# A change to a kernel

A Trainium2 kernel in raw Bass. Each change is traced through the code before it is run; then its result is given, and at the end why.

## The inputs

From the reference program:

~~~python
D_MODEL = 1024
BATCH = 1
SEQ = 256
DEPTH = 2
N_EVEN = (DEPTH + 1) // 2
N_ODD = DEPTH // 2
NORM_EPS = 1e-6
D_FF = 2816
CONV_WIDTH = D_MODEL // 2
CONV_GROUPS = 8
CONV_TAPS = 3
RWKV_WIDTH = D_MODEL - CONV_WIDTH
RWKV_HEAD = 64
RWKV_HEADS = RWKV_WIDTH // RWKV_HEAD
DECAY_RANK = 32
ICLR_RANK = 32
GATE_RANK = 96
RWKV_GN_EPS = 64e-5
RWKV_SHIFT_COLS = 3 * RWKV_WIDTH + DECAY_RANK + ICLR_RANK + GATE_RANK
EVEN_IN = 3 * CONV_WIDTH + RWKV_SHIFT_COLS
_RWKV_SPLITS = (RWKV_WIDTH, 2 * RWKV_WIDTH, 3 * RWKV_WIDTH,
                3 * RWKV_WIDTH + DECAY_RANK, 3 * RWKV_WIDTH + DECAY_RANK + ICLR_RANK)
MLA_HEADS = 8
Q_RANK = 384
KV_RANK = 256
NOPE_DIM = 128
ROPE_DIM = 64
V_DIM = 128
QK_DIM = NOPE_DIM + ROPE_DIM
ODD_IN = Q_RANK + KV_RANK + ROPE_DIM
ROPE_THETA = 10000.0
Q_BLOCK = 128
ATTN_SCALE = QK_DIM ** -0.5
DEPTH_2 = 1
CHUNK = 64
D_CONV = 512
CONV_WIDTH_2 = 31
N_HEADS = 8
HEAD_DIM = 64
D_ATTN = N_HEADS * HEAD_DIM
D_MIX = D_CONV + D_ATTN
EPS = 1e-6
def setup_inputs(seed=0):
    out = dict(first_inputs(seed))
    for name, value in second_inputs(seed + 1).items():
        if name != "x":
            out[name + "_2"] = value
    return out
def setup_inputs(seed=0):
    import zlib
    import numpy as np
    out = dict(_drawn_inputs(seed))
    spreads = {}
    factors = {'rwkv_w_up': 3.009,
     'rwkv_k_k': 4.663,
     'rwkv_k_a': 7.826,
     'rwkv_ln_w': 8.0,
     'rwkv_ln_b': 5.745,
     'mla_q_a_norm': 8.0,
     'mla_kv_a_norm': 8.0,
     'mla_q_norm': 8.0,
     'mla_k_norm': 8.0,
     'ffn1_norm_2': 3.399,
     'conv_b_2': 3.432,
     'conv_ln_b_2': 7.648,
     'out_norm_conv_2': 12.328,
     'ffn2_norm_2': 4.72,
     'mix_norm_2': 3.93,
     'conv_ln_g_2': 4.027,
     'out_norm_attn_2': 8.0}
    for name, (base, spread) in spreads.items():
        noise = np.random.default_rng([zlib.crc32(name.encode()), seed]).standard_normal(out[name].shape)
        drawn = base * np.exp(spread * noise) if base else spread * noise
        out[name] = __import__('jax').numpy.asarray(drawn.astype(out[name].dtype))
    for name, factor in factors.items():
        out[name] = (out[name] * factor).astype(out[name].dtype)
    return out
~~~

## The kernel

This version passes the check below. Parts that the changes do not touch are left out, as marked.

~~~python
from contextlib import ExitStack
import numpy as np
import concourse.bass as bass
from concourse import mybir
F32 = mybir.dt.float32
F32R = mybir.dt.float32r
I32 = mybir.dt.int32
ALU = mybir.AluOpType
ACT = mybir.ActivationFunctionType
X = mybir.AxisListType.X
P = 128
T = 256
D = 1024
KD = D // P
# ... lines 15 to 26 left out
LOG_W = float(np.exp(-0.5))
# ... lines 28 to 42 left out
    def done(self, instruction, name):
        self.finished += 1
        assert self.value[name] == self.finished, (name, self.value[name], self.finished)
        instruction.then_inc(self.sem, 1)
LEVELS = (2, 4, 8, 16, 32)
CONST_COLS = {}
# ... lines 49 to 84 left out
PARAM_COLS = {}
# ... lines 86 to 123 left out
def blocks(w, cols=P):
# ... lines 125 to 129 left out
def weight_units(a):
# ... lines 131 to 141 left out
    def ffn(gate, up, down):
# ... lines 143 to 199 left out
def build(nc, units_gu, units_dn, x_in, positions, constants, params, low_rank, final_gain, out, stages=STAGES):
    first_pair, n_units = [], 0
# ... lines 202 to 205 left out
    with ExitStack() as ctx:
# ... lines 207 to 215 left out
        h_hi, h_lo = sb("h_hi", [P, KD, T], F32R), sb("h_lo", [P, KD, T], F32R)
        silu = sb("silu", [P, 2, T])
# ... lines 218 to 232 left out
        banks = ctx.enter_context(nc.psum_tensor("banks", [P, 8, 512], F32))
        def const(name, n=P):
            return cst[0:n, CONST_COLS[name]]
        def pcol(name, i=0, n=P, at=0):
            c = PARAM_COLS[name].start + i
            return par[at:at + n, c:c + 1]
# ... lines 239 to 263 left out
        def landed(eng, sems, pair, p):
            eng.wait_ge(sems[p], 16 * (pair + 1))
# ... lines 266 to 268 left out
        def hi_gu(act, pair, p):
            landed(act, gu_landed, pair, p)
            count(act, gu_used, 2 * pair + p - 1)
            nc.scalar.copy(gu_hi[:, p, :], raw_gu[:, p, :]).then_inc(gu_hi_ready, 1)
        def hi_dn(act, pair, p, n=DN):
# ... lines 274 to 276 left out
        def lo_gu(dve, pair, p):
            dve.wait_ge(gu_hi_ready, 2 * pair + p + 1)
            nc.vector.tensor_tensor(gu_lo[:, p, :], raw_gu[:, p, :], gu_hi[:, p, :].bitcast(F32),
                                    ALU.subtract).then_inc(gu_lo_ready, 1)
        def lo_dn(dve, pair, p, n=DN):
            dve.wait_ge(dn_hi_ready, 2 * pair + p + 1)
            count(dve, dn_lo_ready, 2 * pair + p)
            nc.vector.tensor_tensor(dn_lo[:, p, 0:n], raw_dn[:, p, 0:n], dn_hi[:, p, 0:n].bitcast(F32),
                                    ALU.subtract).then_inc(dn_lo_ready, 1)
        def lo_dn_pool(pool, pair, p, n=DN):
            pool.wait_ge(dn_hi_ready, 2 * pair + p + 1)
            count(pool, dn_lo_ready, 2 * pair + p)
            nc.gpsimd.tensor_tensor(dn_lo[:, p, 0:n], raw_dn[:, p, 0:n], dn_hi[:, p, 0:n].bitcast(F32),
                                    ALU.subtract).then_inc(dn_lo_ready, 1)
# ... lines 291 to 301 left out
        def h_hi_act(act, s):
            for b in range(4):
                act.wait_ge(xT_ready, 4 * s + b + 1)
                for i in range(2):
                    k = 2 * b + i
                    ins = nc.scalar.activation(h_hi[:, k, :], banks[:, first_bank(s) + b, i * T:(i + 1) * T], ACT.Copy,
                                               scale=pcol("norms", s * KD + k))
# ... lines 309 to 313 left out
        def squares_act(act, s, t, loaded=False):
            if t == 0 and not loaded:
                nc.scalar.preload_act_table_set("natural_log_exp_and_others")
            if s == 0:
                act.wait_ge(x_loaded[t], 16)
            else:
                act.wait_ge(x_ready, 4 * s - 2 + 2 * t)
            nc.scalar.activation(xn[:, t, :], x[:, t, :], ACT.Square,
                                 accum_out=sumsq[:, t:t + 1]).then_inc(squares_ready, 1)
        def inverse_root_act(act, s):
# ... lines 324 to 327 left out
            nc.scalar.activation(rstd[:, :], rstd[:, :], ACT.Exp, scale=-0.5).then_inc(rstd_ready, 1)
# ... lines 329 to 366 left out
        def add_to_x(dve, s):
            if s + 1 < len(stages) and stages[s] != "ffn":
                lo_gu(dve, first_pair[s + 1], 0)
            if stages[s] == "ffn":
                dve.wait_ge(half_ready, ffn_index(s) + 1)
            elif stages[s] == "fox":
                wait(dve, FX, "act", "rs_conv")
                wait(dve, FX, "dve", ("attn", 3))
            scale = rstd_half if stages[s] == "ffn" else FST["rs_conv"] if stages[s] == "fox" else None
            for t in range(2):
                for c in range(2):
                    if 2 * t + c < 3:
                        dve.wait_ge(quarters_summed, 3 * s + 2 * t + c + 1)
                    else:
                        dve.wait_ge(gu_used if stages[s] == "even" else dn_used, last_unit[s])
                    nc.vector.scalar_tensor_tensor(
                        out=x[:, t, c * 512:(c + 1) * 512], in0=banks[:, (0 if stages[s] == "mla" else 4) + 2 * t + c, :],
                        scalar=1.0 if scale is None else scale[:, t:t + 1],
                        in1=x[:, t, c * 512:(c + 1) * 512], op0=ALU.mult, op1=ALU.add).then_inc(x_ready, 1)
        def ffn_act(act, pair, p, f, ahead):
            hi_dn(act, pair, p)
            act.wait_ge(gate_ready, f + 1)
            nc.scalar.activation(silu[:, p, :], silu[:, p, :], ACT.Silu).then_inc(silu_ready, 1)
            act.wait_ge(act_ready, f + 1)
            nc.scalar.copy(act_hi[:, p, :], act32[:, p, :]).then_inc(act_hi_ready, 1)
            if ahead:
                hi_gu(act, pair + 1, p)
        def ffn_dve(dve, pair, p, f, ahead):
            dve.wait_ge(gu_used, 2 * pair + p + 1)
            nc.vector.tensor_tensor(silu[:, p, :], banks[:, p, 0:T], rstd_row, ALU.mult).then_inc(gate_ready, 1)
            dve.wait_ge(silu_ready, f + 1)
            nc.vector.tensor_tensor(act32[:, p, :], silu[:, p, :], banks[:, p, T:2 * T],
                                    ALU.mult).then_inc(act_ready, 1)
            dve.wait_ge(act_hi_ready, f + 1)
            nc.vector.tensor_tensor(act_lo[:, p, :], act32[:, p, :], act_hi[:, p, :].bitcast(F32),
                                    ALU.subtract).then_inc(act_lo_ready, 1)
            if ahead:
                lo_gu(dve, pair + 1, p)
        def ffn_up(pe, pair, p, f, norm=None):
            if norm == 0:
                pe.wait_ge(first_gate, 2)
            else:
                pe.wait_ge(gu_lo_ready, 2 * pair + p + 1)
            count(pe, act_ready, f - 1)
            for side in range(2):
                if norm == 0 and side == 1:
                    pe.wait_ge(gu_lo_ready, 1)
                for k in range(KD):
                    if norm is not None and side == 0 and k % 2 == 0:
                        pe.wait_ge(h_lo_ready, 4 * norm + k // 2 + 1)
                    w = slice((side * KD + k) * P, (side * KD + k + 1) * P)
                    ins = three_products(banks[:, p, side * T:(side + 1) * T],
                                         (gu_hi[:, p, w], gu_lo[:, p, w]), (h_hi[:, k, :], h_lo[:, k, :]),
                                         k == 0, k == KD - 1)
            ins.then_inc(gu_used, 1)
        def ffn_down(pe, pair, p, f, first, last):
            pe.wait_ge(dn_lo_ready, 2 * pair + p + 1)
            pe.wait_ge(act_lo_ready, f + 1)
            for t in range(2):
                tok = slice(t * P, (t + 1) * P)
                for c in range(2):
                    w = slice(c * 512, (c + 1) * 512)
# ... lines 429 to 433 left out
        def ffn_number(s):
            return FFN_UNITS * sum(k == "ffn" for k in stages[:s])
        HALF = FFN_UNITS // 2
        def ffn_all_act(act, s):
            b, f = first_pair[s], ffn_number(s)
            if s == 0:
                h_hi_act(act, s)
                landed(act, gu_landed, 0, 0)
                nc.scalar.copy(gu_hi[:, 0, UP_HALF], raw_gu[:, 0, UP_HALF]).then_inc(gu_hi_ready, 1)
                hi_gu(act, 0, 1)
                for t in range(2):
                    squares_act(act, s, t)
# ... lines 446 to 454 stand in the diff
                for p in range(early, 2):
                    hi_gu(act, b, p)
            nc.scalar.preload_act_table(ACT.Silu)
            rstd_row_act(act, s)
# ... lines 459 to 467 left out
            ffn_act(act, b + i, 0, f + 2 * i, s + 1 < len(stages))
            ffn_act(act, b + i, 1, f + 2 * i + 1, False)
        def ffn_all_dve(dve, s):
            b, f = first_pair[s], ffn_number(s)
            if s == 0:
# ... lines 473 to 475 left out
                nc.vector.tensor_tensor(gu_lo[:, 0, GATE_HALF], raw_gu[:, 0, GATE_HALF], gu_hi[:, 0, GATE_HALF].bitcast(F32),
                                        ALU.subtract).then_inc(first_gate, 1)
            h_lo_dve(dve, s)
            if s > 0 and stages[s - 1] in ("ffn", "mla", "fox"):
                lo_gu(dve, b, 1)
                rstd_row_dve(dve, s)
            else:
                if s == 0:
                    dve.wait_ge(gu_hi_ready, 1)
                    nc.vector.tensor_tensor(gu_lo[:, 0, UP_HALF], raw_gu[:, 0, UP_HALF], gu_hi[:, 0, UP_HALF].bitcast(F32),
                                            ALU.subtract).then_inc(gu_lo_ready, 1)
# ... lines 487 to 501 left out
            ffn_dve(dve, b + i, 0, f + 2 * i, s + 1 < len(stages))
            ffn_dve(dve, b + i, 1, f + 2 * i + 1, False)
            add_to_x(dve, s)
        def ffn_all_pool(pool, s):
            b = first_pair[s]
# ... lines 507 to 511 left out
        def ffn_all_pe(pe, s):
            b, f = first_pair[s], ffn_number(s)
# ... lines 514 to 524 left out
        def unit(s, u):
            return first_pair[s] + u // 2, u % 2
        def split_act(act, s, u, n=DN):
            if 2 * first_pair[s] + u + 1 < last_unit[s]:
                hi_gu(act, *unit(s, u + 1))
# ... lines 530 to 534 left out
        def gu_weights(pe, s, u):
            pair, p = unit(s, u)
            pe.wait_ge(gu_lo_ready, 2 * pair + p + 1)
            return lambda a, n: (gu_hi[:, p, a:a + n], gu_lo[:, p, a:a + n])
        def dn_weights(pe, s, u):
            pair, p = unit(s, u)
            pe.wait_ge(dn_lo_ready, 2 * pair + p + 1)
# ... lines 542 to 546 left out
        def part_used(eng, s, u, part):
            eng.wait_ge((gu_used, dn_used)[part], 2 * first_pair[s] + u + 1)
# ... lines 549 to 557 left out
        D_AT = ((7, 0), (2, 0), (7, 256))
# ... lines 559 to 612 left out
        def rows64(g):
            return slice(64 * g, 64 * g + 64)
# ... lines 615 to 649 left out
        def even_act(act, s):
# ... lines 651 to 654 left out
            def evac(i):
                after(act, "pe", ("tile", i))
                if i < MIXED:
                    m = 96 if i in LOW_TILES else P
                    ins = nc.scalar.activation(tile_target(i), tile_place(i), ACT.Copy,
                                               scale=omu[0:m, mix_column(i):mix_column(i) + 1])
# ... lines 661 to 689 left out
            nc.scalar.activation(rstd[:, 1:2], rstd[:, 1:2], ACT.Exp, scale=-0.5).then_inc(rstd_ready, 1)
# ... lines 691 to 731 left out
            for name, slot, i, sign in (("e0", E0, 1, -1.0), ("em", EM, 0, 1.0), ("e1", E1, 0, -1.0)):
                done(nc.scalar.activation(c4(slot).rearrange("p j (m t) -> p j m t", m=2), sums[:, i], ACT.Exp,
                                          scale=sign * LOG_W), name)
# ... lines 735 to 817 left out
        def even_dve(dve, s):
            done = EV["dve"].done
            tt, ts, stt = nc.vector.tensor_tensor, nc.vector.tensor_scalar, nc.vector.scalar_tensor_tensor
# ... lines 821 to 823 left out
            cols = lambda name, n: par[:, PARAM_COLS[name].start:PARAM_COLS[name].start + n]
# ... lines 825 to 1029 left out
        def even_pe(pe, s):
            done = EV["pe"].done
            mm = nc.tensor.matmul
# ... lines 1033 to 1186 left out
            for n in range(3):
                m, c = divmod(n, 2)
                for j in range(4):
                    for g in range(2):
                        bank, at = D_AT[n]
# ... lines 1192 to 1262 left out
        def wait(eng, S, who, name):
            eng.wait_ge(S[who].sem, S[who].value[name])
# ... lines 1265 to 1338 left out
            def done(ins, name):
                MS["pool"].done(ins, name)
                pool.wait_ge(MS["pool"].sem, MS["pool"].finished)
# ... lines 1342 to 1430 left out
        def mla_act(act, s):
# ... lines 1432 to 1456 left out
            def hi_c(blocks, bank, at, gain):
                for i, j in enumerate(blocks):
                    ins = nc.scalar.activation(h_hi[:, j, :], banks[:, bank, (at + i) * T:(at + i + 1) * T], ACT.Copy,
                                               scale=gain[i])
# ... lines 1461 to 1480 left out
            def value(g, t):
                mla_there(act, s, ("v", g, t))
                done(nc.scalar.activation(v_mla[:, t, g * 512:(g + 1) * 512], banks[:, 6 + t, :], ACT.Copy,
                                          scale=MST["sig_kv"][:, t:t + 1]), ("v", g, t))
# ... lines 1485 to 1493 left out
            def queries(g, t):
                mla_there(act, s, ("q", g, t))
                wait(act, MS, "dve", ("ss_k", g, t))
                for i in range(2):
                    bank = 4 * g + 2 * t + i
# ... lines 1499 to 1510 left out
            def exponentials(g, i):
                wait(act, MS, "dve", ("shift", g, i))
                for hh in (2 * i, 2 * i + 1):
                    for b, cols in enumerate(BLOCKS_Q):
                        ins = nc.scalar.activation(probs[g][:, hh, cols], banks[:, 4 * g + hh, cols], ACT.Exp,
                                                   bias=softmax_cols(g, "shift")[:, hh, b:b + 1],
                                                   scale=of_heads["rs_q"][:, g, b, hh:hh + 1],
# ... lines 1518 to 1575 left out
        def mla_dve(dve, s):
            tt, ts, stt = nc.vector.tensor_tensor, nc.vector.tensor_scalar, nc.vector.scalar_tensor_tensor
# ... lines 1578 to 1703 left out
        def mla_pe(pe, s):
            done = MS["pe"].done
            mm = nc.tensor.matmul
            tokens = lambda t: slice(t * P, (t + 1) * P)
# ... lines 1708 to 1825 left out
            def attend(g):
                for i in range(2):
                    wait(pe, MS, "dve", ("probs", g, i))
                    for hh in (2 * i, 2 * i + 1):
                        for c in range(3):
                            ins = nc.tensor.transpose(banks[:, 4 * g + hh, c * P:(c + 1) * P],
                                                      probs[g][:, hh, c * P:(c + 1) * P], ident)
                    done(ins, ("probsT", g, i))
                for i in range(2):
                    wait(pe, MS, "act", ("probsT", g, i))
                    for hh in (2 * i, 2 * i + 1):
                        h = 4 * g + hh
                        o = banks[:, 4 * g + 2 * i, hh % 2 * T:(hh % 2 + 1) * T]
                        pt = probsT[g][:, hh, :]
                        mm(o, v_mla[:, 0, h * P:(h + 1) * P], pt[:, 0:T], start=True, stop=False)
                        ins = mm(o[:, P:T], v_mla[:, 1, h * P:(h + 1) * P], pt[:, T:3 * P], start=False, stop=True)
# ... lines 1842 to 1864 left out
        MIX["mla"] = {"pe": mla_pe, "act": mla_act, "dve": mla_dve, "pool": mla_pool, "early": mla_early_pool}
# ... lines 1866 to 1875 left out
        u_pad, acc, k_ch, q_ch, sq_o = (by_block(Fx[n]) for n in ("u_pad", "acc", "kT", "qT", "sq"))
# ... lines 1877 to 1882 left out
        fox_mask, select_r = (act_hi[:, :, :].rearrange("p a t -> p (a t)")[:, c] for c in (slice(0, 3 * P), slice(3 * P, 3 * P + 8)))
        fox_ident, c_rows = (act_lo[:, :, :].rearrange("p a t -> p (a t)")[:, c] for c in (slice(0, P), slice(P, 4 * P)))
        at, FST = 0, {}
        for name, n in (("rstd8", 2), ("z", 16), ("low", 16), ("soft", 16), ("bn", 12), ("mv", 4), ("rs_var", 2), ("rs_attn", 2),
# ... lines 1887 to 1894 left out
        def fox_names():
            halves = lambda name, g: [(name, g, 0), (name, g, 1)]
            pe = [("ag", 0), ("uT", 0), "fT", ("kT", 0), ("kT", 1), "cum", "q", ("qT", 0), ("qT", 1)]
            pe += halves("scores", 0) + [("uT", 1)] + halves("scores", 1)
            pe += halves("probsT", 0) + halves("probsT", 1) + [("o", 0), ("o", 1)]
            pe += [("accT", 0), ("accT", 1), "ss_attn", ("yT", 0), ("yT", 1), "attn_rows", "ss_conv"]
            act = ["rstd8", ("sig", 0), ("uT", 0), "diag", "k", "f", "exp_f", "ln_f", ("kT", 0), ("kT", 1), "c_hi", "q", ("qT", 0),
# ... lines 1902 to 1908 stand in the diff
            score = lambda g, i: [("max", g, i), ("shift", g, i)]
            dve = [("u", 0)] + taps(0, 0, A[3]) + ["z", "nabs", "low"] + taps(0, A[3], A[4]) + ["logf"] + taps(0, A[4], A[5])
# ... lines 1911 to 1917 stand in the diff
            return {"pe": pe, "act": act, "dve": dve, "pool": pool}
        FX = stage_steps("fox", fox_names())
        fox_consts, fox_mask_ready = sem("fox_consts"), sem("fox_mask_ready")
        def fox_there(eng, s, name):
            ends = {"k": (2, 0), "f": (2, 1), ("ag", 1): (5, 0), "v": (6, 1)}
# ... lines 1923 to 1933 left out
        def fox_pool(pool, s):
            pool.wait_ge(fox_consts, 16)
            pool.wait_ge(x_ready, 4 * s)
            nc.gpsimd.tensor_copy(select_r, select)
            nc.gpsimd.tensor_copy(fox_ident, ident)
            nc.gpsimd.tensor_scalar(fox_mask, const("causal"), -1.0e30, None, ALU.max).then_inc(fox_mask_ready, 1)
        def fox_act(act, s):
            done = FX["act"].done
            cp = nc.scalar.copy
            hi_gu(act, *unit(s, 1))
            hi_dn(act, *unit(s, 0))
            nc.scalar.preload_act_table_set("natural_log_exp_and_others")
            h_hi_act(act, s)
            for t in range(2):
                squares_act(act, s, t, loaded=True)
            inverse_root_act(act, s)
            act.wait_ge(rstd_ready, rstds_before(s) + 2)
            done(nc.scalar.activation(FST["rstd8"], rstd[:, :], ACT.Copy, scale=FOX_SCALE), "rstd8")
            hi_dn(act, *unit(s, 1))
            hi_gu(act, *unit(s, 2))
            hi_dn(act, *unit(s, 2), 64)
            def sigmoids(i):
                fox_there(act, s, ("ag", i))
                for t in range(2):
                    ins = nc.scalar.activation(sig[:, t, i * T:(i + 1) * T], banks[:, 4 + 2 * i + t, T:2 * T], ACT.Sigmoid,
                                               scale=rstd[:, t:t + 1])
# ... lines 1960 to 1963 left out
            def tokens_scaled(name, dst, bank, scale):
                fox_there(act, s, name)
                for t in range(2):
                    ins = nc.scalar.activation(dst[:, t, :], banks[:, bank + t, :], ACT.Copy, scale=scale[:, t:t + 1])
                done(ins, name)
            def turned(name, dst, bank):
                for b in range(2):
                    wait(act, FX, "pe", (name, b))
                    done(cp(dst[:, 2 * b:2 * b + 2, :].rearrange("p j t -> p (j t)"), banks[:, bank + b, :]), (name, b))
            def exponentials(g, i):
                wait(act, FX, "dve", ("shift", g, i))
                for hh in (2 * i, 2 * i + 1):
                    for b, cols in enumerate(BLOCKS_Q):
                        ins = nc.scalar.activation(f_probs[g][:, hh, cols], banks[:, hh, cols], ACT.Exp,
                                                   bias=softmax_cols(g, "shift")[:, hh, b:b + 1],
                                                   accum_out=softmax_cols(g, "sum")[:, hh, b:b + 1])
                done(ins, ("exp", g, i))
            def normalized(g, i):
                wait(act, FX, "dve", ("recip", g, i))
                for hh in (2 * i, 2 * i + 1):
                    for b, cols in enumerate(BLOCKS_Q):
                        part = f_probs[g][:, hh, cols]
                        ins = nc.scalar.activation(part, part, ACT.Copy, scale=softmax_cols(g, "max")[:, hh, b:b + 1])
                done(ins, ("probs", g, i))
            def turned_probs(g, i):
                wait(act, FX, "pe", ("probsT", g, i))
                b = probs_bank(g, i)
                done(cp(f_probsT[g][:, 2 * i:2 * i + 2, :], banks[:, b:b + 2, 0:3 * P]), ("probsT", g, i))
            def outputs(g):
# ... lines 1993 to 2002 stand in the diff
                done(nc.scalar.activation(dst, dst, ACT.Exp, scale=-0.5), "rs_" + name)
            sigmoids(0)
            wait(act, FX, "pool", "pads")
            u_turned(0)
            hi_gu(act, *unit(s, 3))
            hi_dn(act, *unit(s, 3))
            for n in range(2 * PE_TAPS):
                tap, j = OWN_TAPS + n // 2, 2 + n % 2
                ins = nc.scalar.activation(tap_diag[:, n, :], ident, ACT.Copy, scale=pcol("long_w", 4 * tap + j))
            done(ins, "diag")
            tokens_scaled("k", k_tok, 6, rstd)
            hi_gu(act, *unit(s, 4))
# ... lines 2015 to 2021 left out
            hi_gu(act, *unit(s, 5))
            turned("kT", k_ch, 0)
            wait(act, FX, "pe", "cum")
            for at, n in ((0, P), (P, 2 * P)):
                ins = nc.scalar.activation(c_rows[:, at:at + n], banks[:, 2, 256:256 + n], ACT.Copy, scale=-1.0)
# ... lines 2027 to 2029 left out
            hi_gu(act, *unit(s, 6))
            turned("qT", q_ch, 2)
# ... lines 2032 to 2038 left out
            hi_gu(act, *unit(s, 7))
            u_turned(1)
            hi_dn(act, *unit(s, 7))
            nc.scalar.preload_act_table_set("natural_log_exp_and_others")
# ... lines 2043 to 2046 left out
            normalized(1, 1)
            turned_probs(0, 1)
            hi_gu(act, *unit(s, 8))
            tokens_scaled("v", v_fox, 4, rstd)
            turned_probs(1, 0)
            turned_probs(1, 1)
# ... lines 2053 to 2058 stand in the diff
            wait(act, FX, "pe", "ss_attn")
            column_roots("attn", banks[:, 7, 0:2], FST["rs_attn"], 1.0 / RW)
            hi_dn(act, *unit(s, 9))
            for b in range(2):
                wait(act, FX, "pe", ("yT", b))
                for i in range(2):
                    j = 2 * b + i
                    ins = nc.scalar.activation(z_ch[:, j, :], banks[:, 6 + b, i * T:(i + 1) * T], ACT.Silu,
                                               scale=pcol("cln_g", j), bias=pcol("cln_b", j))
            done(ins, "silu")
            wait(act, FX, "act", "silu")
# ... lines 2070 to 2075 stand in the diff
            tt, ts, stt = nc.vector.tensor_tensor, nc.vector.tensor_scalar, nc.vector.scalar_tensor_tensor
            done = FX["dve"].done
            h_lo_dve(dve, s)
            lo_dn(dve, *unit(s, 0))
            lo_gu(dve, *unit(s, 1))
            lo_dn(dve, *unit(s, 1))
            lo_gu(dve, *unit(s, 2))
            def gated(i):
                wait(dve, FX, "act", ("sig", i))
                for t in range(2):
                    ins = stt(out=u_tok[:, t, i * T:(i + 1) * T], in0=banks[:, 4 + 2 * i + t, 0:T], scalar=rstd[:, t:t + 1],
                              in1=sig[:, t, i * T:(i + 1) * T], op0=ALU.mult, op1=ALU.mult)
                done(ins, ("u", i))
            def taps(i, first, last):
                for tap in range(first, last):
                    for j in (2 * i, 2 * i + 1):
                        w, src = pcol("long_w", 4 * tap + j), u_pad[:, j, tap:tap + T]
                        if tap == 0:
                            ins = ts(acc[:, j, :], src, w, pcol("long_b", j), ALU.mult, ALU.add)
                        else:
                            wait(dve, FX, "dve", ("tap", tap - 1, j))
                            ins = stt(out=acc[:, j, :], in0=src, scalar=w, in1=acc[:, j, :], op0=ALU.mult, op1=ALU.add)
                        done(ins, ("tap", tap, j))
            def shifts(g, i):
                wait(dve, FX, "pe", ("scores", g, i))
                heads = slice(2 * i, 2 * i + 2)
                for b, cols in enumerate(BLOCKS_Q):
                    ins = nc.vector.reduce_max(softmax_cols(g, "max")[:, heads, b:b + 1],
                                               banks[:, 2 * i:2 * i + 2, cols], X)
                done(ins, ("max", g, i))
                wait(dve, FX, "dve", ("max", g, i))
                done(ts(softmax_cols(g, "shift")[:, heads, :], softmax_cols(g, "max")[:, heads, :], -1.0, None, ALU.mult),
                     ("shift", g, i))
            def reciprocals(g, i):
                wait(dve, FX, "act", ("exp", g, i))
                heads = slice(2 * i, 2 * i + 2)
# ... lines 2112 to 2123 stand in the diff
            wait(dve, FX, "act", ("uT", 0))
            taps(0, 0, A[0])
            lo_gu(dve, *unit(s, 3))
            taps(0, A[0], A[1])
            lo_dn(dve, *unit(s, 3))
            taps(0, A[1], A[2])
            lo_gu(dve, *unit(s, 4))
            taps(0, A[2], A[3])
            wait(dve, FX, "pe", "fT")
            eight = lambda ap, t: ap[:, 8 * t:8 * t + 8]
            for t in range(2):
                ins = stt(out=eight(FST["z"], t), in0=banks[:, 3, 8 * t:8 * t + 8], scalar=rstd[:, t:t + 1],
# ... lines 2136 to 2138 left out
            done(stt(out=FST["soft"], in0=FST["z"], scalar=-1.0, in1=FST["z"], op0=ALU.mult, op1=ALU.min), "nabs")
            done(ts(FST["low"], FST["z"], 0.0, None, ALU.min), "low")
            lo_dn(dve, *unit(s, 4))
            taps(0, A[3], A[4])
            wait(dve, FX, "act", "ln_f")
            twice = lambda ap: ap.rearrange("p (t i c) -> p t i c", t=2, i=1).to_broadcast([P, 2, 2, 8])
            wait(dve, FX, "pool", "pads")
            wait(dve, FX, "dve", "low")
            done(tt(logf.rearrange("p t (i c) -> p t i c", c=8)[:, :, 0:5:4, :], twice(FST["low"]), twice(FST["soft"]),
                    ALU.subtract), "logf")
            lo_gu(dve, *unit(s, 5))
            taps(0, A[4], A[5])
            wait(dve, FX, "act", "c_hi")
            for at, n in ((0, P), (P, 2 * P)):
                ins = stt(out=c_rows[32:40, at:at + n], in0=banks[32:40, 2, 256:256 + n], scalar=-1.0,
                          in1=c_rows[32:40, at:at + n].bitcast(F32), op0=ALU.mult, op1=ALU.subtract)
            done(ins, "c_lo")
            lo_dn(dve, *unit(s, 5))
            taps(0, A[5], A[6])
            lo_gu(dve, *unit(s, 6))
            shifts(0, 0)
            taps(0, A[6], A[7])
            shifts(0, 1)
            taps(0, A[7], A[8])
# ... lines 2163 to 2165 left out
            taps(0, A[8], A[9])
            gated(1)
            taps(0, A[9], A[10])
            wait(dve, FX, "act", ("uT", 1))
            taps(1, 0, B[0])
            shifts(1, 0)
            taps(1, B[0], B[1])
# ... lines 2173 to 2177 left out
            taps(1, B[1], B[2])
            outputs(0)
            taps(1, B[2], B[3])
            outputs(1)
            lo_gu(dve, *unit(s, 8))
            taps(1, B[3], B[4])
# ... lines 2184 to 2189 left out
            wait(dve, FX, "act", "rs_var")
            for t in range(2):
                done(ts(y_tok[:, t, :], banks[:, 4 + t, :], mean_var[:, t, 0:1], FST["rs_var"][:, t:t + 1],
                        ALU.subtract, ALU.mult), ("yn", t))
            lo_dn(dve, *unit(s, 8))
            lo_gu(dve, *unit(s, 9))
            for j in range(4):
                wait(dve, FX, "act", ("hi_conv", j))
                done(stt(out=h_lo[:, j, :], in0=z_ch[:, j, :], scalar=pcol("out_conv", j), in1=h_hi[:, j, :].bitcast(F32),
                         op0=ALU.mult, op1=ALU.subtract), ("lo_conv", j))
            lo_dn(dve, *unit(s, 9))
            wait(dve, FX, "act", "rs_attn")
            wait(dve, FX, "pe", "attn_rows")
            for t in range(2):
                for c in range(2):
                    half = x[:, t, c * 512:(c + 1) * 512]
                    done(stt(out=half, in0=banks[:, 2 * t + c, :], scalar=FST["rs_attn"][:, t:t + 1], in1=half,
                             op0=ALU.mult, op1=ALU.add), ("attn", 2 * t + c))
            add_to_x(dve, s)
        def fox_pe(pe, s):
            done = FX["pe"].done
            mm = nc.tensor.matmul
            tokens = lambda t: slice(t * P, (t + 1) * P)
            gained_pe(pe, s)
            def block(k, t):
                return h_hi[:, k, tokens(t)], h_lo[:, k, tokens(t)]
            def project(bank, ks, w, base, n=512):
                for i, k in enumerate(ks):
                    for t in range(2):
                        ins = three_products(banks[:, bank + t, 0:n], block(k, t), w(base + i * n, n), k == 0, k == KD - 1)
# ... lines 2220 to 2224 left out
            def turn(bank, at, source):
                for t in range(2):
                    ins = nc.tensor.transpose(banks[:, bank, at + t * P:at + (t + 1) * P], source[:, t], ident)
                return ins
            def turn_u(i):
                wait(pe, FX, "dve", ("u", i))
                for jj in range(2):
                    ins = turn(6 * i, jj * T, u_tok[:, :, i * T + jj * P:i * T + (jj + 1) * P])
                done(ins, ("uT", i))
            def turn_heads(name, source, bank):
                wait(pe, FX, "act", name[0])
                for b in range(2):
                    for jj in range(2):
                        ins = turn(bank + b, jj * T, source[:, :, (2 * b + jj) * P:(2 * b + jj + 1) * P])
# ... lines 2239 to 2256 left out
            for t in range(2):
                ins = nc.tensor.transpose(banks[:, 3, 8 * t:8 * t + 8], f_rows[:, tokens(t)], ident[0:HEADS, 0:HEADS])
# ... lines 2259 to 2265 left out
            mm(banks[:, 2, 256:512], logf[:, 0, :], upto, start=True, stop=False)
            done(mm(banks[:, 2, 256 + P:512], logf[:, 1, :], upto[:, 0:P], start=False, stop=True), "cum")
# ... lines 2268 to 2270 left out
            wait(pe, FX, "dve", "c_lo")
            turn_heads("qT", q_tok, 2)
            project(6, (2, 3), dn(4), 0).then_inc(dn_used, 1)
            def scores(g):
# ... lines 2275 to 2289 stand in the diff
                for hh in range(2):
                    for c in range(3):
                        ins = nc.tensor.transpose(banks[:, probs_bank(g, i) + hh, c * P:(c + 1) * P],
                                                  f_probs[g][:, 2 * i + hh, c * P:(c + 1) * P], ident)
                done(ins, ("probsT", g, i))
            def attend(g):
                wait(pe, FX, "act", ("probsT", g, 1))
# ... lines 2297 to 2303 stand in the diff
                done(ins, ("o", g))
            def out_row(first_bank_, k, w, base, first, last):
                for t in range(2):
                    for c in range(2):
# ... lines 2308 to 2312 left out
            def column_sums(bank, source, name):
                for t in range(2):
                    for j in range(4):
                        ins = mm(banks[:, bank, t:t + 1], source[:, j, tokens(t)], const("ones")[:, 0:1], start=j == 0,
# ... lines 2317 to 2333 left out
            turn_probs(1, 0)
            turn_probs(1, 1)
            wait(pe, FX, "act", "v")
            attend(0)
            attend(1)
# ... lines 2339 to 2346 stand in the diff
                    nc.tensor.transpose(banks[:, 4 + t, j * P:(j + 1) * P], acc[:, j, tokens(t)], ident)
                for n in range(2 * PE_TAPS):
                    tap, j = OWN_TAPS + n // 2, 2 + n % 2
                    mm(banks[:, 4 + t, j * P:(j + 1) * P], u_pad[:, j, tap + t * P:tap + (t + 1) * P], tap_diag[:, n, :],
                       start=n == 0, stop=False)
            wait(pe, FX, "dve", ("tap", OWN_TAPS - 1, 3))
            for t in range(2):
# ... lines 2354 to 2360 stand in the diff
            wait(pe, FX, "act", "rs_attn")
            wait(pe, FX, "dve", ("yn", 1))
            for b in range(2):
                for jj in range(2):
                    ins = turn(6 + b, jj * T, y_tok[:, :, (2 * b + jj) * P:(2 * b + jj + 1) * P])
                done(ins, ("yT", b))
# ... lines 2367 to 2378 left out
        MIX["fox"] = {"pe": fox_pe, "act": fox_act, "dve": fox_dve, "pool": fox_pool, "early": fox_early_pool}
        block = ctx.enter_context(nc.Block())
        @block.sync
        def _(sp):
            for t in range(2):
                sp.dma_start(x[:, t, :], x_in[:, t, :]).then_inc(x_loaded[t], 16)
            def load(pair, p):
                count(sp, gu_lo_ready, 2 * pair + p - 1)
                sp.dma_start(raw_gu[:, p, :], units_gu[bass.ds(2 * pair + p, 1), :, :].rearrange("a p n -> p (a n)")
                             ).then_inc(gu_landed[p], 16)
                count(sp, dn_lo_ready, 2 * pair + p - 1)
                sp.dma_start(raw_dn[:, p, :], units_dn[bass.ds(2 * pair + p, 1), :, :].rearrange("a p n -> p (a n)")
# ... lines 2391 to 2395 left out
            rest = slice(CONST_COLS["ones"].stop, CONSTS)
            sp.dma_start(cst[:, rest], constants[:, rest]).then_inc(consts_loaded, 16)
            sp.dma_start(lora[:, :, :], low_rank).then_inc(consts_loaded, 16)
            with sp.Fori(1, n_units // 2) as pair:
                load(pair, 0)
                load(pair, 1)
            sp.wait_ge(x_ready, 4 * len(stages) - 4)
            sp.dma_start(gain_row, final_gain.to_broadcast([P, D])).then_inc(gain_loaded, 16)
            sp.wait_ge(x_ready, 4 * len(stages) + 2)
# ... lines 2405 to 2407 left out
        def _(pool):
# ... lines 2409 to 2411 left out
            for s, kind in enumerate(stages):
                if kind == "ffn":
                    if s + 1 < len(stages) and "early" in MIX.get(stages[s + 1], {}):
                        pool.wait_ge(consts_loaded, 32)
                        MIX[stages[s + 1]]["early"](pool, s + 1)
# ... lines 2417 to 2421 left out
        def _(act):
            early = slice(0, CONST_COLS["ones"].stop)
            act.dma_start(cst[:, early], constants[:, early]).then_inc(ident_loaded, 16)
            act.dma_start(par[:, :], params).then_inc(params_loaded, 16)
            nc.scalar.preload_act_table_set("natural_log_exp_and_others")
            act.wait_ge(params_loaded, 16)
            act.wait_ge(eps_ready, 3)
            for s, kind in enumerate(stages):
                if kind == "ffn":
# ... lines 2431 to 2433 left out
            rstd_of(act, len(stages))
# ... lines 2435 to 2486 left out
~~~

## The check

Each version is built for the chip and then run in the instruction-level simulator with its race detector on. The run must end, and the outputs must be finite and agree with the reference within bounds. A version can fail by a data race, a semaphore race, a deadlock, NaN or inf, wrong values, a read of memory that it has not written, or a refusal by the build. The simulator fills memory that was never written with NaN and refuses most reads of bytes that still belong to an earlier tile. The race detector takes semaphore waits and drains, with what follows from them, as order. Queue order serves between TensorE's matmuls and transposes, except in the row-tile case below; on another engine it does not order a compute instruction's write after an earlier compute instruction's read, whatever the distance. It also counts as data races, when nothing orders them, two engines on one PSUM bank and 32-partition quadrant, reads included; two matmuls from different row tiles of one tiling mode into one bank and quadrant; and two Pool instructions in which different Q7 cores both read or both write the same 16 partitions, the cores being counted from each operand's start partition. A wait on an engine's compute instruction covers its earlier compute instructions. Most reads of SBUF or PSUM bytes last written under another tensor's name are refused, padding included.

## Change 1, to the kernel above

~~~diff
--- before.py
+++ after.py
@@ -446,9 +446,9 @@
                 inverse_root_act(act, s)
             else:
                 early = 2 if stages[s - 1] != "even" else 1
-                for p in range(stages[s - 1] == "ffn", early):
+                for p in range(stages[s - 1] in ("ffn", "fox"), early):
                     hi_gu(act, b, p)
-                squares_act(act, s, 0)
+                squares_act(act, s, 0, loaded=stages[s - 1] == "fox")
                 h_hi_act(act, s)
                 squares_act(act, s, 1)
                 inverse_root_act(act, s)
@@ -1902,7 +1902,7 @@
                    ("qT", 1)]
             act += halves("exp", 0) + halves("probs", 0) + [("sig", 1), ("uT", 1)] + halves("exp", 1)
             act += [("probsT", 0, 0)] + halves("probs", 1) + [("probsT", 0, 1), "v"] + halves("probsT", 1)
-            act += [("o", 0), ("o", 1), "ln_var", "rs_var", "ln_attn", "rs_attn", "silu"]
+            act += [("hi_attn", j) for j in range(4)] + ["sq_attn", "ln_var", "rs_var", "ln_attn", "rs_attn", "silu"]
             act += [("hi_conv", j) for j in range(4)] + ["sq_conv", "ln_conv", "rs_conv"]
             taps = lambda i, a, b: [("tap", tap, j) for tap in range(a, b) for j in (2 * i, 2 * i + 1)]
             A, B = TAP_SPLIT
@@ -1911,7 +1911,8 @@
             dve += ["c_lo"] + taps(0, A[5], A[6]) + score(0, 0) + taps(0, A[6], A[7]) + score(0, 1) + taps(0, A[7], A[8])
             dve += halves("recip", 0) + taps(0, A[8], A[9]) + [("u", 1)] + taps(0, A[9], A[10])
             dve += taps(1, 0, B[0]) + score(1, 0) + taps(1, B[0], B[1]) + score(1, 1) + halves("recip", 1)
-            dve += taps(1, B[1], B[2]) + [("lo_attn", 0)] + taps(1, B[2], B[3]) + [("lo_attn", 1)] + taps(1, B[3], B[4])
+            dve += taps(1, B[1], B[2]) + [("lo_attn", 0), ("lo_attn", 1)] + taps(1, B[2], B[3])
+            dve += [("lo_attn", 2), ("lo_attn", 3)] + taps(1, B[3], B[4])
             dve += [("bn", 0), ("bn", 1), ("mv", 0), ("mv", 1), ("yn", 0), ("yn", 1)]
             dve += [("lo_conv", j) for j in range(4)] + [("attn", b) for b in range(4)]
             pool = ["pads"]
@@ -1993,10 +1994,8 @@
                 wait(act, FX, "pe", ("o", g))
                 for jj in range(2):
                     j = 2 * g + jj
-                    nc.scalar.activation(h_hi[:, 4 + j, :], banks[:, 6 + g, jj * T:(jj + 1) * T], ACT.Copy,
-                                         scale=pcol("out_attn", j))
-                done(nc.scalar.activation(sq_o[:, 2 * g:2 * g + 2, :].rearrange("p j t -> p (j t)"), banks[:, 6 + g, :],
-                                          ACT.Square), ("o", g))
+                    done(nc.scalar.activation(h_hi[:, 4 + j, :], banks[:, (6, 4)[g] + jj, 0:T], ACT.Copy,
+                                              scale=pcol("out_attn", j)), ("hi_attn", j))
             def column_roots(name, src, dst, scale):
                 done(nc.scalar.activation(dst, src, ACT.Ln, scale=scale, bias=eps_col[:, 0:1]), "ln_" + name)
                 wait(act, FX, "act", "ln_" + name)
@@ -2053,6 +2052,10 @@
             outputs(0)
             outputs(1)
             hi_dn(act, *unit(s, 8))
+            wait(act, FX, "dve", ("lo_attn", 3))
+            for g in range(2):
+                ins = nc.scalar.activation(sq_o[:, 2 * g:2 * g + 2, :], banks[:, (6, 4)[g]:(6, 4)[g] + 2, 0:T], ACT.Square)
+            done(ins, "sq_attn")
             hi_gu(act, *unit(s, 9))
             wait(act, FX, "dve", ("mv", 1))
             column_roots("var", mean_var[:, :, 1], FST["rs_var"], 1.0)
@@ -2070,6 +2073,8 @@
             for j in range(4):
                 done(nc.scalar.activation(h_hi[:, j, :], z_ch[:, j, :], ACT.Copy, scale=pcol("out_conv", j)), ("hi_conv", j))
             done(nc.scalar.activation(sq_z, z_ch, ACT.Square), "sq_conv")
+            nc.scalar.preload_act_table_set("natural_log_exp_and_others")
+            hi_gu(act, first_pair[s + 1], 0)
             wait(act, FX, "pe", "ss_conv")
             column_roots("conv", banks[:, 0, 0:2], FST["rs_conv"], 1.0 / RW)
         def fox_dve(dve, s):
@@ -2112,12 +2117,11 @@
                 done(nc.vector.reciprocal(softmax_cols(g, "max")[:, heads, :], softmax_cols(g, "sum")[:, heads, :]),
                      ("recip", g, i))
             def outputs(g):
-                wait(dve, FX, "act", ("o", g))
                 for jj in range(2):
                     j = 2 * g + jj
-                    ins = stt(out=h_lo[:, 4 + j, :], in0=banks[:, 6 + g, jj * T:(jj + 1) * T], scalar=pcol("out_attn", j),
-                              in1=h_hi[:, 4 + j, :].bitcast(F32), op0=ALU.mult, op1=ALU.subtract)
-                done(ins, ("lo_attn", g))
+                    wait(dve, FX, "act", ("hi_attn", j))
+                    done(stt(out=h_lo[:, 4 + j, :], in0=banks[:, (6, 4)[g] + jj, 0:T], scalar=pcol("out_attn", j),
+                             in1=h_hi[:, 4 + j, :].bitcast(F32), op0=ALU.mult, op1=ALU.subtract), ("lo_attn", j))
             A, B = TAP_SPLIT
             gated(0)
             lo_dn(dve, *unit(s, 2), 64)
@@ -2275,15 +2279,16 @@
                 for i in range(2):
                     if g:
                         wait(pe, FX, "act", ("exp", 0, i))
-                    for hh in (2 * i, 2 * i + 1):
+                    pair = (2 * i, 2 * i + 1)
+                    for hh in pair:
                         h = 4 * g + hh
-                        r, j = rows64(h % 2), h // 2
-                        bank = banks[:, hh, :]
-                        mm(bank[:, 0:3 * P], select_r[:, h:h + 1].to_broadcast([P, P]), c_rows[:, :],
+                        mm(banks[:, hh, 0:3 * P], select_r[:, h:h + 1].to_broadcast([P, P]), c_rows[:, :],
                            start=True, stop=False)
-                        mm(bank[:, 0:3 * P], fox_ident, fox_mask, start=False, stop=False)
-                        mm(bank[:, 0:P], q_ch[r, j, tokens(0)], k_ch[r, j, tokens(0)], start=False, stop=False)
-                        ins = mm(bank[:, P:3 * P], q_ch[r, j, tokens(1)], k_ch[r, j, :], start=False, stop=True)
+                        mm(banks[:, hh, 0:3 * P], fox_ident, fox_mask, start=False, stop=False)
+                    for q, keys, cols in ((0, slice(0, P), slice(0, P)), (1, slice(0, T), slice(P, 3 * P))):
+                        for hh in pair:
+                            r, j = rows64(hh % 2), 2 * g + i
+                            ins = mm(banks[:, hh, cols], q_ch[r, j, tokens(q)], k_ch[r, j, keys], start=False, stop=q == 1)
                     done(ins, ("scores", g, i))
             def turn_probs(g, i):
                 wait(pe, FX, "act", ("probs", g, i))
@@ -2297,7 +2302,7 @@
                 for i in range(2):
                     for hh in (2 * i, 2 * i + 1):
                         h = 4 * g + hh
-                        o = banks[rows64(h % 2), 6 + g, i * T:(i + 1) * T]
+                        o = banks[rows64(h % 2), (6, 4)[g] + i, 0:T]
                         pt = f_probsT[g][:, hh, :]
                         mm(o, v_fox[:, 0, h * 64:(h + 1) * 64], pt[:, 0:T], start=True, stop=False)
                         ins = mm(o[:, P:T], v_fox[:, 1, h * 64:(h + 1) * 64], pt[:, T:3 * P], start=False, stop=True)
@@ -2339,8 +2344,11 @@
             wait(pe, FX, "dve", ("lo_attn", 0))
             w = gu(7)
             out_row(0, 4, w, 0, True, False)
+            wait(pe, FX, "dve", ("lo_attn", 1))
             out_row(0, 5, w, D, False, False).then_inc(gu_used, 1)
             wait(pe, FX, "act", "diag")
+            wait(pe, FX, "act", "sq_attn")
+            wait(pe, FX, "dve", ("lo_attn", 3))
             wait(pe, FX, "dve", ("tap", LONG_TAPS - 1, 1))
             for t in range(2):
                 for j in range(2):
@@ -2354,7 +2362,6 @@
                 for j in (2, 3):
                     ins = mm(banks[:, 4 + t, j * P:(j + 1) * P], acc[:, j, tokens(t)], ident, start=False, stop=j == 3)
                 done(ins, ("accT", t))
-            wait(pe, FX, "dve", ("lo_attn", 1))
             out_row(0, 6, dn(7), 0, False, False).then_inc(dn_used, 1)
             column_sums(7, sq_o, "ss_attn")
             w = gu(8)
~~~

### Trace

1. The hunks in order.
- H1, `ffn_all_act`: after a fox stage `hi_gu(act, b, 0)` is skipped, and so is the table preload.
- H2, H3, `fox_names`: act gets `hi_attn` 0..3 and `sq_attn` in place of `("o", g)`; dve gets `lo_attn` 0..3.
- H4, act `outputs`: reads bank `(6, 4)[g] + jj`, columns 0:T, one `done` per j; the Square leaves.
- H5: new Squares into `sq_o` from banks 6:8 and 4:6, behind dve `("lo_attn", 3)`.
- H6: end of `fox_act`: a preload and `hi_gu(act, first_pair[s + 1], 0)` (`gu_hi[:, 0]`, `gu_hi_ready`, `gu_used`).
- H7, dve `outputs`: one wait per j on `hi_attn`, same new banks.
- H8, `scores`: matmuls on banks 0..3 reordered.
- H9, `attend`: outputs go to banks 6, 7 (g=0) and 4, 5 (g=1).
- H10, H11, `fox_pe`: waits on `lo_attn` 1 and 3 and on `sq_attn` added; the later `lo_attn` 1 wait removed.

2. Name order (H2, H3) against the assert in `done`. Act calls `done` for `hi_attn` 0, 1, 2, 3, then `sq_attn`, then `ln_var`, as listed. Dve runs `taps(1, B[1], B[2])`, `outputs(0)` (`lo_attn` 0, 1), `taps(1, B[2], B[3])`, `outputs(1)` (`lo_attn` 2, 3), `taps(1, B[3], B[4])`. Both lists match the calls, so the assert holds.

3. H1 and H6, the count of `gu_hi_ready`. `range(True, 2)` yields only p=1, so the copy for p=0 moves to the end of `fox_act` and the total is unchanged. The fox stage has units 0..9, so with b = `first_pair[s]` the next pair is b+5. The copy waits `count(act, gu_used, 2*(b+5)+0-1)`, which is 2b+9 increments: unit 8, the last user of slot 0. Its DMA needs `gu_lo_ready` at 2b+9, from `lo_gu(dve, *unit(s, 8))`, issued long before. The reader `lo_gu(dve, first_pair[s + 1], 0)` at the head of `add_to_x` waits `gu_hi_ready >= 2b+11`. Before the change that increment came after `rs_conv`, with the same `gu_used` wait.

4. Can H6 close a cycle? The copy now precedes `column_roots("conv", ...)`. A cycle needs unit 8's `gu_used` increment to depend on `rs_conv` or on later act work. `rs_conv` is waited for in `add_to_x` on dve, after `lo_gu`, which already needed that increment in the old order. Lines 2367 to 2378 are left out. Of the printed lines, none makes TensorE wait on `rs_conv`. The last table use before the next `squares_act` is Ln/Exp, so `loaded=True` finds the same set active.

5. H8, row tiles. For i=0, g=0 the order is: select and mask into bank 0, select and mask into bank 1, then q=0: hh=0 (rows 0:64, bank 0), hh=1 (rows 64:128, bank 1), then q=1 likewise. For i=1, banks 2 and 3; for g=1, j = 2+i. Do two row tiles of one mode write one bank? Within a bank every 64-row matmul uses `rows64(hh % 2)` with fixed hh, so bank hh always sees the same tile, for both g. The index `2 * g + i` equals `h // 2`: h=5 gives 2, and g=1, i=0 gives 2; h=7 gives 3. `start=True` is the first matmul of each bank, once per bank. `done` sits on the last matmul; the Trainium skill, "TensorE: Matmul & The Clock Gate", states that matmuls start and end in program order. The check's exception for row tiles is for one bank and quadrant; the hh even matmul just before writes another bank, and a wait on an engine's compute instruction covers its earlier compute instructions.

6. H9, accumulation. g=0: i=0 puts h=0 on partitions 0:64 and h=1 on 64:128 of bank 6, columns 0:256; i=1 does the same in bank 7. g=1 uses banks 4 and 5. Each `start=True` clears only its own two quadrants, and its `start=False` partner follows at once onto columns 128:256. The readers take block j = 2g+jj from bank `(6, 4)[g] + jj`, where heads 4g+2jj and 4g+2jj+1 landed. The mapping agrees for j = 0..3.

7. Are the new banks free when `attend` writes them? Banks 4, 5: act reads them in `tokens_scaled("v", v_fox, 4, rstd)`, and `wait(pe, FX, "act", "v")` precedes `attend(0)`. Dve read them in `gated(0)`, covered by `wait(pe, FX, "dve", ("u", 0))`. Banks 6, 7 were both `attend` targets already; bank 7 is now written by `attend(0)`, whose only wait is `("probsT", 0, 1)`. The definition of `probs_bank` is left out. From the act order, `turned_probs(0, 1)` is covered by "v", but `turned_probs(1, 0)` and `(1, 1)` come after "v". The old `attend(0)` wrote bank 6 without waiting for them, so g=1's pairs b:b+2 exclude bank 6; holding bank 7 alone would need a pair 7:9, outside 8 banks. `attend(1)` waits `("probsT", 1, 1)`, which covers all four copies before banks 4, 5 are written.

8. H4 and H7, two engines on one bank. TensorE's `attend(1)` writes 4, 5 while act reads 6, 7: disjoint. Dve reads bank 6 after `hi_attn` 0 while act reads bank 7; it reads bank 7 after `hi_attn` 1 while act is on 4; bank 4 after `hi_attn` 2 while act is on 5. Each dve read follows the act read of the same bank. The Squares wait `("lo_attn", 3)`, after all four dve reads. The Trainium skill, "PSUM — Partial Sum Buffer", counts read against read as a collision, and this wait removes it.

9. H5 operands. `sq_o[:, 2g:2g+2, :]` is [128, 2, 256] and the input is [128, 2, 256] over two banks; `turned_probs` has the same form of input, and an ACT read of fp32 PSUM is legal. `sq_o` is written later than before, by the same engine under the same name. Its reader `column_sums(7, sq_o, "ss_attn")` follows `wait(pe, FX, "act", "sq_attn")`.

10. Cycle through `sq_attn`? Act order: `outputs(1)`, `hi_dn(unit 8)`, wait `lo_attn` 3, Squares. Dve reaches `lo_attn` 3 needing only `hi_attn` 3 and its taps; `lo_gu(unit 8)` comes after. `hi_dn` of unit 8 waits, by the `hi_gu` pattern (its body is left out), for 2b+7 uses, unit 6, the "v" projection, earlier than `attend`. Unit 7's `dn_used` comes after the `sq_attn` wait, and its waiter `hi_dn(unit 9)` comes after the Squares. `hi_gu(unit 9)` needs unit 7's `gu_used`, given before the `sq_attn` wait. No cycle forms.

11. H10, H11. `out_row` k=4 reads `h_hi/h_lo[:, 4]` after `lo_attn` 0, k=5 after `lo_attn` 1, k=6 and later after `lo_attn` 3; each `lo_attn` follows its `hi_attn`. The transposes into banks 4, 5 follow both `sq_attn` and `lo_attn` 3, the last readers. `column_sums` into bank 7 and the `yT` turns into 6, 7 come later still. The removed wait is subsumed.

12. Weighing. No step led to a fault. The riskiest new access is the overwrite of banks 4 and 5 by the `acc` transposes, closed by `wait(pe, FX, "act", "sq_attn")` and `wait(pe, FX, "dve", ("lo_attn", 3))`; next is `attend(0)` on bank 7, closed in step 7. The version is expected to pass.

Verdict before the run: it passes the check (chance of passing: 77 in 100).

### Result

The version passed the check. It also gave the right result on a Trainium2 chip.

## Why change 1 passed

A near version failed with a data race:

~~~text
PsumBankConflict: PSUM bank conflict (core 0): DVE READ(banks) and the earlier Activation READ(banks) both use PSUM bank 6, partitions 0-31, and nothing orders them: the earlier instruction is Activation instruction #842 and engine DVE is only synchronized with Activation instructions through #841.
Prior Instruction I-1530 : ACT Activation out=[dt.float32r@h_hi_set+1280:[[2048, 128], [1, 256]]] in=[dt.float32@banks_set+3328:[[4096, 128], [1, 256]], 0, dt.float32@par_set+398:[[409, 128], [1, 1]], 0] func=ActivationFunctionType.Copy  update:S[fox_act_steps]++1
[cut]
~~~

From that version to this one (the hunks that bear on the fault; 2 others are left out):

~~~diff
--- before.py
+++ after.py
@@ -1995,5 +1995,5 @@
                 for jj in range(2):
                     j = 2 * g + jj
-                    done(nc.scalar.activation(h_hi[:, 4 + j, :], banks[:, 6 + g, jj * T:(jj + 1) * T], ACT.Copy,
+                    done(nc.scalar.activation(h_hi[:, 4 + j, :], banks[:, (6, 4)[g] + jj, 0:T], ACT.Copy,
                                               scale=pcol("out_attn", j)), ("hi_attn", j))
             def column_roots(name, src, dst, scale):
@@ -2052,6 +2052,9 @@
             outputs(0)
             outputs(1)
-            done(nc.scalar.activation(sq_o.rearrange("p (g j) t -> p g (j t)", g=2), banks[:, 6:8, :], ACT.Square), "sq_attn")
             hi_dn(act, *unit(s, 8))
+            wait(act, FX, "dve", ("lo_attn", 3))
+            for g in range(2):
+                ins = nc.scalar.activation(sq_o[:, 2 * g:2 * g + 2, :], banks[:, (6, 4)[g]:(6, 4)[g] + 2, 0:T], ACT.Square)
+            done(ins, "sq_attn")
             hi_gu(act, *unit(s, 9))
             wait(act, FX, "dve", ("mv", 1))
@@ -2118,5 +2121,5 @@
                     j = 2 * g + jj
                     wait(dve, FX, "act", ("hi_attn", j))
-                    done(stt(out=h_lo[:, 4 + j, :], in0=banks[:, 6 + g, jj * T:(jj + 1) * T], scalar=pcol("out_attn", j),
+                    done(stt(out=h_lo[:, 4 + j, :], in0=banks[:, (6, 4)[g] + jj, 0:T], scalar=pcol("out_attn", j),
                              in1=h_hi[:, 4 + j, :].bitcast(F32), op0=ALU.mult, op1=ALU.subtract), ("lo_attn", j))
             A, B = TAP_SPLIT
@@ -2300,5 +2303,5 @@
                     for hh in (2 * i, 2 * i + 1):
                         h = 4 * g + hh
-                        o = banks[rows64(h % 2), 6 + g, i * T:(i + 1) * T]
+                        o = banks[rows64(h % 2), (6, 4)[g] + i, 0:T]
                         pt = f_probsT[g][:, hh, :]
                         mm(o, v_fox[:, 0, h * 64:(h + 1) * 64], pt[:, 0:T], start=True, stop=False)
~~~

The easiest place to break was the per-block hand-over in the two `outputs` functions. Once VectorE waits per j, `wait(dve, FX, "act", ("hi_attn", j))`, it reads block j while ScalarE is free to read block j+1. The deciding rule is the check's, and the Trainium skill, "PSUM — Partial Sum Buffer", agrees: two engines on one bank and quadrant collide, read against read, even on disjoint columns.

The near version kept blocks 0 and 1 in one bank, `banks[:, 6 + g, jj * T:(jj + 1) * T]`. The message names the ScalarE Copy at `banks_set+3328`, which is 6·512 + 256, the second half of bank 6, written to `h_hi_set+1280`, block 5, so j=1. VectorE was synchronized only through #841; its read is likely the j=0 one.

This version gives each block its own bank, `banks[:, (6, 4)[g] + jj, 0:T]`: 6, 7, 4, 5. The kernel before the change shared banks safely, because `wait(dve, FX, "act", ("o", g))` sat behind all of ScalarE's reads of that bank. The Squares reread all four banks and are held by `wait(act, FX, "dve", ("lo_attn", 3))`; dropping that line alone was not run.

The trace in hindsight. Step 8 decided it: one bank per block, and the Squares behind `("lo_attn", 3)`. Step 10 guessed the left-out body of `hi_dn` and took unit 6 for the "v" projection from `"v": (6, 1)`. Step 7 inferred `probs_bank`, which is left out, and named only `gated(0)` as a VectorE reader of banks 4, 5. Step 4 rested on the left-out end of `fox_pe`. The pass settles these doubts for the check: no cycle through the moved `hi_gu` or `sq_attn`, `attend(0)` free to write bank 7, and the row-tile point of step 5 raising no race. The chip run gave the right result as well.

To carry over. When a ScalarE-to-VectorE wait is split into one wait per block of PSUM, check that the block VectorE reads and the block ScalarE reads next lie in different banks or quadrants. Check too that any later reread by ScalarE waits for VectorE's last read of those banks.
